# Moved waits, reordered weight-split and attention steps, re-rolled W_OUT loops, and a final sum of squares partly taken on TensorE

A Trainium2 kernel in raw Bass, reviewed for correctness before it was run.

## The reference

~~~python
import jax, jax.numpy as jnp
from jax import lax
import numpy as np
D_MODEL = 2048
BATCH = 1
SEQ = 256
DEPTH = 1
DEC_BATCH = 1
DEC_SEQ = 64
PAST_LEN = 256
CHUNK = 64
D_CONV = 1024
CONV_WIDTH = 31
N_HEADS = 16
HEAD_DIM = 128
D_ATTN = N_HEADS * HEAD_DIM
IDX_HEADS = 16
IDX_DIM = 64
TOPK_MAX = 256
Q_BLOCK = 128
D_FF = -(-8 * D_MODEL // (3 * 256)) * 256
EPS = 1e-6
SPLITS = [D_CONV, D_CONV, D_ATTN, D_ATTN, D_ATTN, IDX_HEADS * IDX_DIM, IDX_DIM, IDX_HEADS, D_MODEL, D_MODEL]
D_IN = sum(SPLITS)
SPLIT_POINTS = [int(p) for p in np.cumsum(SPLITS)[:-1]]
kernel_name = "chunk_causal_conformer_dsa_hybrid_step"
def _rms_norm(x, g):
    xf = x.astype(jnp.float32)
    y = xf * lax.rsqrt(jnp.mean(xf * xf, axis=-1, keepdims=True) + EPS)
    return (y * g.astype(jnp.float32)).astype(x.dtype)
def _layer_norm(x, g, b):
    xf = x.astype(jnp.float32)
    mu = jnp.mean(xf, axis=-1, keepdims=True)
    var = jnp.mean(jnp.square(xf - mu), axis=-1, keepdims=True)
    y = (xf - mu) * lax.rsqrt(var + EPS)
    return (y * g.astype(jnp.float32) + b.astype(jnp.float32)).astype(x.dtype)
def _pre_mix(x, g_mix, w_in, idx_ln_g, idx_ln_b):
    B, T, _ = x.shape
    h = _rms_norm(x, g_mix)
    z = h @ w_in
    a, b, q, k, v, qi, ki, wi, ga, gb = jnp.split(z, SPLIT_POINTS, axis=-1)
    u = a * jax.nn.sigmoid(b)
    q = q.reshape(B, T, N_HEADS, HEAD_DIM)
    k = k.reshape(B, T, N_HEADS, HEAD_DIM)
    v = v.reshape(B, T, N_HEADS, HEAD_DIM)
    qi = qi.reshape(B, T, IDX_HEADS, IDX_DIM)
    ki = _layer_norm(ki, idx_ln_g, idx_ln_b)
    return u, q, k, v, qi, ki, wi, ga, gb
def _depthwise_causal_conv(u_padded, conv_w, conv_b):
    y = lax.conv_general_dilated(
        u_padded, conv_w[:, None, :], window_strides=(1,), padding='VALID',
        dimension_numbers=('NWC', 'WIO', 'NWC'), feature_group_count=D_CONV)
    return y + conv_b
def _sparse_attend(q, qi, wi, qpos, k, v, ki, topk):
    L = k.shape[0]
    kpos = jnp.arange(L, dtype=jnp.int32)
    limit = (qpos // CHUNK + 1) * CHUNK
    admissible = kpos[None, :] < limit[:, None]
    logits = jnp.einsum('qhd,ld->qhl', qi.astype(jnp.float32), ki.astype(jnp.float32)) * (IDX_DIM ** -0.5)
    score = jnp.einsum('qh,qhl->ql', wi.astype(jnp.float32) * (IDX_HEADS ** -0.5), jax.nn.relu(logits))
    score = jnp.where(admissible, score, -jnp.inf)
    _, sel = lax.top_k(score, topk)
    valid = jnp.take_along_axis(admissible, sel, axis=1)
    kg = k[sel]
    vg = v[sel]
    s = jnp.einsum('qhd,qkhd->qhk', q, kg, preferred_element_type=jnp.float32) * (HEAD_DIM ** -0.5)
    s = jnp.where(valid[:, None, :], s, -jnp.inf)
    p = jax.nn.softmax(s, axis=-1)
    o = jnp.einsum('qhk,qkhd->qhd', p.astype(v.dtype), vg)
    return o.reshape(q.shape[0], D_ATTN)
def _prompt_attention(q, qi, wi, k, v, ki):
    B, S = q.shape[0], q.shape[1]
    nb = S // Q_BLOCK
    topk = min(TOPK_MAX, S // 4)
    fold = lambda t: t.reshape((B * nb, Q_BLOCK) + t.shape[2:])
    b_ids = jnp.repeat(jnp.arange(B, dtype=jnp.int32), nb)
    blk_ids = jnp.tile(jnp.arange(nb, dtype=jnp.int32), B)
    def body(item):
        qb, qib, wib, bi, j = item
        qpos = j * Q_BLOCK + jnp.arange(Q_BLOCK, dtype=jnp.int32)
        return _sparse_attend(qb, qib, wib, qpos, k[bi], v[bi], ki[bi], topk)
    o = lax.map(body, (fold(q), fold(qi), fold(wi), b_ids, blk_ids))
    return o.reshape(B, S, D_ATTN)
def _sample_attention(q, qi, wi, k, v, ki, ck, cv, cki):
    P, T = ck.shape[1], q.shape[1]
    topk = min(TOPK_MAX, (P + T) // 4)
    qpos = P + jnp.arange(T, dtype=jnp.int32)
    def body(item):
        qb, qib, wib, kb, vb, kib, ckb, cvb, ckib = item
        return _sparse_attend(qb, qib, wib, qpos,
                              jnp.concatenate([ckb, kb], axis=0),
                              jnp.concatenate([cvb, vb], axis=0),
                              jnp.concatenate([ckib, kib], axis=0), topk)
    return lax.map(body, (q, qi, wi, k, v, ki, ck, cv, cki))
def _post_mix(x, conv_pre, attn_o, ga, gb, conv_ln_g, conv_ln_b, w_conv_out, w_attn_out,
              w_out, g_ffn, w_gate, w_up, w_down):
    c = jax.nn.silu(_layer_norm(conv_pre, conv_ln_g, conv_ln_b)) @ w_conv_out
    a = attn_o @ w_attn_out
    m = jax.nn.sigmoid(ga) * c + jax.nn.sigmoid(gb) * a
    x = x + m @ w_out
    h = _rms_norm(x, g_ffn)
    return x + (jax.nn.silu(h @ w_gate) * (h @ w_up)) @ w_down
def setup_inputs(seed: int = 0) -> dict:
    key = jax.random.key(seed)
    ks = jax.random.split(key, 32)
    f32 = jnp.float32
    nrm = lambda k, shape, s: jax.random.normal(k, shape, f32) * s
    return {
        'x_prompt': nrm(ks[0], (BATCH, SEQ, D_MODEL), 1.0),
        'x_sample': nrm(ks[1], (DEC_BATCH, DEC_SEQ, D_MODEL), 1.0),
        'cache_conv': nrm(ks[2], (DEPTH, DEC_BATCH, CONV_WIDTH - 1, D_CONV), 0.5),
        'cache_k': nrm(ks[3], (DEPTH, DEC_BATCH, PAST_LEN, N_HEADS, HEAD_DIM), 1.0),
        'cache_v': nrm(ks[4], (DEPTH, DEC_BATCH, PAST_LEN, N_HEADS, HEAD_DIM), 1.0),
        'cache_kidx': nrm(ks[5], (DEPTH, DEC_BATCH, PAST_LEN, IDX_DIM), 1.0),
        'g_mix': 1.0 + nrm(ks[6], (DEPTH, D_MODEL), 0.02),
        'w_in': nrm(ks[7], (DEPTH, D_MODEL, D_IN), D_MODEL ** -0.5),
        'conv_w': nrm(ks[8], (DEPTH, CONV_WIDTH, D_CONV), CONV_WIDTH ** -0.5),
        'conv_b': nrm(ks[9], (DEPTH, D_CONV), 0.01),
        'conv_ln_g': 1.0 + nrm(ks[10], (DEPTH, D_CONV), 0.02),
        'conv_ln_b': nrm(ks[11], (DEPTH, D_CONV), 0.01),
        'w_conv_out': nrm(ks[12], (DEPTH, D_CONV, D_MODEL), D_CONV ** -0.5),
        'idx_ln_g': 1.0 + nrm(ks[13], (DEPTH, IDX_DIM), 0.02),
        'idx_ln_b': nrm(ks[14], (DEPTH, IDX_DIM), 0.01),
        'w_attn_out': nrm(ks[15], (DEPTH, D_ATTN, D_MODEL), D_ATTN ** -0.5),
        'w_out': nrm(ks[16], (DEPTH, D_MODEL, D_MODEL), D_MODEL ** -0.5),
        'g_ffn': 1.0 + nrm(ks[17], (DEPTH, D_MODEL), 0.02),
        'w_gate': nrm(ks[18], (DEPTH, D_MODEL, D_FF), D_MODEL ** -0.5),
        'w_up': nrm(ks[19], (DEPTH, D_MODEL, D_FF), D_MODEL ** -0.5),
        'w_down': nrm(ks[20], (DEPTH, D_FF, D_MODEL), D_FF ** -0.5),
        'g_final': 1.0 + nrm(ks[21], (D_MODEL,), 0.02),
    }
def reference(x_prompt, x_sample, cache_conv, cache_k, cache_v, cache_kidx, g_mix, w_in, conv_w,
              conv_b, conv_ln_g, conv_ln_b, w_conv_out, idx_ln_g, idx_ln_b, w_attn_out, w_out,
              g_ffn, w_gate, w_up, w_down, g_final):
    xp, xs = x_prompt, x_sample
    conv_p, k_p, v_p, kidx_p = [], [], [], []
    conv_s, k_s, v_s, kidx_s = [], [], [], []
    for l in range(DEPTH):
        u, q, k, v, qi, ki, wi, ga, gb = _pre_mix(xp, g_mix[l], w_in[l], idx_ln_g[l], idx_ln_b[l])
        u_pad = jnp.pad(u, ((0, 0), (CONV_WIDTH - 1, 0), (0, 0)))
        conv_pre = _depthwise_causal_conv(u_pad, conv_w[l], conv_b[l])
        attn_o = _prompt_attention(q, qi, wi, k, v, ki)
        xp = _post_mix(xp, conv_pre, attn_o, ga, gb, conv_ln_g[l], conv_ln_b[l], w_conv_out[l],
                       w_attn_out[l], w_out[l], g_ffn[l], w_gate[l], w_up[l], w_down[l])
        conv_p.append(u_pad[:, -(CONV_WIDTH - 1):, :])
        k_p.append(k)
        v_p.append(v)
        kidx_p.append(ki)
        u, q, k, v, qi, ki, wi, ga, gb = _pre_mix(xs, g_mix[l], w_in[l], idx_ln_g[l], idx_ln_b[l])
        u_cat = jnp.concatenate([cache_conv[l].astype(u.dtype), u], axis=1)
        conv_pre = _depthwise_causal_conv(u_cat, conv_w[l], conv_b[l])
        attn_o = _sample_attention(q, qi, wi, k, v, ki, cache_k[l], cache_v[l], cache_kidx[l])
        xs = _post_mix(xs, conv_pre, attn_o, ga, gb, conv_ln_g[l], conv_ln_b[l], w_conv_out[l],
                       w_attn_out[l], w_out[l], g_ffn[l], w_gate[l], w_up[l], w_down[l])
        conv_s.append(u_cat[:, -(CONV_WIDTH - 1):, :])
        k_s.append(k)
        v_s.append(v)
        kidx_s.append(ki)
    y_prompt = _rms_norm(xp, g_final)
    y_sample = _rms_norm(xs, g_final)
    return (y_prompt, y_sample,
            jnp.stack(conv_p), jnp.stack(k_p), jnp.stack(v_p), jnp.stack(kidx_p),
            jnp.stack(conv_s), jnp.stack(k_s), jnp.stack(v_s), jnp.stack(kidx_s))
_drawn_inputs = setup_inputs
def setup_inputs(seed=0):
    import zlib
    import numpy as np
    out = dict(_drawn_inputs(seed))
    spreads = {}
    factors = {'conv_b': 7.544,
     'conv_ln_g': 7.059,
     'conv_ln_b': 30.105,
     'idx_ln_g': 7.847,
     'idx_ln_b': 16.452,
     'g_ffn': 3.999,
     'g_final': 7.642}
    for name, (base, spread) in spreads.items():
        noise = np.random.default_rng([zlib.crc32(name.encode()), seed]).standard_normal(out[name].shape)
        drawn = base * np.exp(spread * noise) if base else spread * noise
        out[name] = __import__('jax').numpy.asarray(drawn.astype(out[name].dtype))
    for name, factor in factors.items():
        out[name] = (out[name] * factor).astype(out[name].dtype)
    return out
~~~

## The kernel before

This version passed the check below.

Parts that the change does not touch are left out, as marked.

~~~python
import concourse.bass as bass
from concourse import mybir
from contextlib import ExitStack
class Stream:
    SLOTS = 4
    def __init__(self, before, loops, n):
        self.n, self.loops = n, loops
        self.start = before.start + before.loops * before.n if before else 0
        self.uses0 = [before.uses0[s] + before.loops * before.per_slot(s) if before else 0
                      for s in range(self.SLOTS)]
        self.before = before
    def per_slot(self, s):
        return len(range(s, self.n, self.SLOTS))
    def count(self, i, u):
        return i * self.n + (self.start + u + 1)
    def fills(self, i, u):
        s = u % self.SLOTS
        return i * self.per_slot(s) + (self.uses0[s] + u // self.SLOTS + 1)
    def freed(self, i, u):
        if u >= self.SLOTS:
            return self.count(i, u - self.SLOTS)
        back = []
# ... lines 23 to 44 left out
def chunk_causal_conformer_kernel(nc, a, o):
    f32, f32r = mybir.dt.float32, mybir.dt.float32r
    ALU, ACT = mybir.AluOpType, mybir.ActivationFunctionType
    ds = bass.ds
    _, TP, D = a["x_prompt"].shape
    TS = a["x_sample"].shape[1]
    T = TP + TS
    PAST, H, HD = a["cache_k"].shape[2:5]
    TAPS, DC = a["conv_w"].shape[1:3]
    PAD = TAPS - 1
    DI = a["cache_kidx"].shape[3]
    HI = 16
    DFF = a["w_gate"].shape[2]
    P = 128
    CHUNK = 64
    EPS = 1e-6
    KD, KC, KF = D // P, DC // P, DFF // P
    KFA = 32
    KFB = KF - KFA
    KU, NU = 4, 256
    SK = PAST + TS
    TOP_P, TOP_S = TP // 4, SK // 4
    assert (TP, TS, PAST, CHUNK, HD, DI) == (256, 64, 256, 64, 128, 64) and TOP_P % 8 == 0 and TOP_S % 8 == 0
    C_A, C_B, C_Q = 0, DC, 2 * DC
    C_K, C_V, C_QI = C_Q + D, C_Q + 2 * D, C_Q + 3 * D
    C_KI = C_QI + HI * DI
    C_GA = C_KI + DI + HI
    C_GB = C_GA + D
    NKI = DI + HI
    PAIRS = H // 2
    SCALE = float(HD) ** -0.5
    IDX_SCALE = float(DI) ** -0.5 * float(HI) ** -0.5
    REMOVED, OUTSIDE, IS_REMOVED, BIG = -3.0e38, -1.0e38, -2.0e38, -1.0e30
    ALL_Q = T
    CW = TP + PAD + TS
    UW = PAD + CW
    W_KI = Stream(None, 1, KD // KU)
    W_QI = Stream(W_KI, HI * DI // NU, KD // KU)
    W_CONV = Stream(W_QI, DC // NU, 2 * KD // KU)
    W_HEAD = Stream(W_CONV, PAIRS, 3 * KD // KU)
    W_MERGE = Stream(W_HEAD, D // NU, (3 * KD + KC) // KU)
    W_OUT = Stream(W_MERGE, D // NU // 2, 2 * KD // KU)
    W_UPA = Stream(W_OUT, KFA // 2, 2 * KD // KU)
    W_DNA = Stream(W_UPA, D // NU, KFA // KU)
    W_UPB = Stream(W_DNA, KFB // 2, 2 * KD // KU)
    W_DNB = Stream(W_UPB, D // NU, KFB // KU)
    ACT_EV, DVE_EV, GROUPS = {}, {}, {}
# ... lines 92 to 106 left out
    with ctx:
# ... lines 108 to 126 left out
        NV = 3 * KD + 3 * KC
        vecs = sb("vecs", [P, NV])
        G_MIX, G_FFN, G_FIN = vecs[:, 0:KD], vecs[:, KD:2 * KD], vecs[:, 2 * KD:3 * KD]
        CONV_B, LN_G, LN_B = (vecs[:, 3 * KD + j * KC:3 * KD + (j + 1) * KC] for j in range(3))
# ... lines 131 to 171 left out
        SW = P + TP + SK
        scr = [sb("scr0", [P, SW]), sb("scr1", [P, SW])]
        bias = sb("bias", [P, SW])
        PW = TP + P + 3 * TS
# ... lines 176 to 218 left out
        M = [ctx.enter_context(nc.psum_tensor(f"M{n}", [P, 512], f32)) for n in range(4)]
        T0, T1, S0, S1 = (ctx.enter_context(nc.psum_tensor(n, [P, 512], f32)) for n in ("T0", "T1", "S0", "S1"))
        SET = [M[0:2], M[2:4]]
        X_BANKS = (*M, T0, T1, S0, S1)
        XS_BANKS = (M[2], M[3], T0, M[1], S1, S0)
        NXS = len(XS_BANKS)
        IDX_BANKS = ((S0, S1), (T0, T1))
        IDX_AT = ((0, 1), (2,), (3,))
        def sem(name):
            return ctx.enter_context(nc.semaphore(name))
# ... lines 229 to 264 left out
        HALVES = (slice(0, D // 2), slice(D // 2, D))
        HEAD_STEPS = ("cached keys", "scores 0", "scores 1", "values", "keys", "probs 0", "out 0", "probs 1", "out 1")
        @block.sync
        def _(sp):
            for t in range(2):
                sp.dma_start(x_tok[:, t, :], a["x_prompt"][0, t * P:(t + 1) * P, :]).then_inc(x_in[t], 16)
            sp.dma_start(x_tok[0:TS, 2, :], a["x_sample"][0]).then_inc(x_in[2], 16)
            def load(ph, i, u, w, k, col, n=NU, also_next=False, waited=False):
                s = u % 4
                if ph.freed(i, u) is not None and not waited:
# ... lines 275 to 318 left out
        def _(pool):
            pool.sem_inc(kv_stored, 1)
            nc.gpsimd.memset(ident[:], 0.0).then_inc(consts, 1)
            nc.gpsimd.memset(ones[:], 1.0).then_inc(consts, 1)
            nc.gpsimd.memset(eps[:], EPS).then_inc(consts, 1)
            pool.wait_ge(consts, 3)
# ... lines 325 to 379 left out
            store_kv(PAIRS - 1)
            pool.wait_ge(kv_out, 64 * PAIRS)
            pool.sem_inc(kv_stored, 1)
            pool.wait_ge(conv_tail_out, 32)
        @block.tensor
        def _(pe):
            mm, tr = nc.tensor.matmul, nc.tensor.transpose
            TOK = [(0, 0, P), (1, P, P), (2, TP, TS)]
            def unit(ph, i, u, k0, first, last, banks, hi, lo, n=NU, free=None, part=None):
                s = u % 4
                pe.wait_ge(hi_ready, ph.count(i, u))
                pe.wait_ge(lo_ready, ph.count(i, u))
                if part is not None:
                    pe.wait_ge(*part)
                tiles = [(b, b * P, min(P, n - b * P)) for b in range((n + P - 1) // P)]
                for b, c, m in tiles:
                    if first and free is not None:
                        pe.wait_ge(free[0], free[1](b))
                    for kk in range(KU):
# ... lines 399 to 403 left out
                        mm(out, w_hi[:, s, wc:wc + m], x_lo, start=False, stop=False)
                        done = mm(out, w_lo[:, s, wc:wc + m], x_hi, start=False, stop=stop)
                    if b == len(tiles) - 1:
                        done.then_inc(units_used, 1)
# ... lines 408 to 446 left out
            for u in range(4):
                unit(W_KI, 0, u, KU * u, u == 0, u == 3, [M[0]], h_hi, h_lo, n=NKI, part=(h_ready, 4 * (u + 1)))
                for k in range(4 * u + 9, min(4 * u + 13, KD)):
                    scaled_tile(k)
            def score_index_head(p, hh):
# ... lines 452 to 454 left out
                pe.wait_ge(relu_done, 4 * p + (hh + 1))
                mm(bank0[:, 0:P], q[:, 0:P], kiT[r, 0:P], start=True, stop=True)
                mm(bank0[:, P:P + TP], q[:, P:TP], kiT[r, 0:TP], start=True, stop=True)
                mm(bank1[0:TS, 0:SK], q[:, TP:T], kiT[r, TP:TP + SK], start=True, stop=True).then_inc(idx_scored, 1)
            for u in range(4):
                unit(W_QI, 0, u, KU * u, u == 0, u == 3, SET[1], h_hi, h_lo)
                if u == 0:
                    pe.wait_ge(act_evac, 1)
                    for t, c, n in TOK:
                        done = tr(T0[0:n, t * NKI:(t + 1) * NKI], kiw[0:NKI, c:c + n], ident[0:NKI, 0:NKI])
                    done.then_inc(kiw_T, 1)
            pe.wait_ge(idx_in, 64)
            pe.wait_ge(ki_done, 2)
            for t in range(2):
                tr(T1[:, t * P:(t + 1) * P], ki_tok[:, t, :], ident[:])
                tr(T0[:, t * P:(t + 1) * P], cki_tok[:, t, :], ident[:])
            tr(T0[:, PAST:SK], ki_tok[0:TS, 2, :], ident[0:TS, 0:TS]).then_inc(kiT_done, 1)
            pe.wait_ge(kiT_ready, 2)
            with pe.Fori(1, W_QI.loops) as i:
                for u in range(4):
                    unit(W_QI, i, u, KU * u, u == 0, u == 3, SET[1], h_hi, h_lo,
                         free=(act_evac, lambda b: at(ACT_EV, W_QI, i, b - 1)))
                    if u == 0:
                        pe.wait_ge(act_evac, at(ACT_EV, W_QI, i, 0))
                    for hh in IDX_AT[u] if u < 3 else ():
                        score_index_head(i - 1, hh)
            def conv_units(i, tail=None):
                for u in range(8):
                    g = u // 4
                    free = None
                    if not isinstance(i, int):
                        free = ((act_evac, lambda b: at(ACT_EV, W_CONV, i, b - 1)),
                                (dve_evac, lambda b: at(DVE_EV, W_CONV, i, b - 1)))[g]
# ... lines 488 to 497 left out
            conv_units(0, last_index_heads)
            with pe.Fori(1, W_CONV.loops) as i:
                conv_units(i)
            pe.wait_ge(act_evac, at(ACT_EV, W_HEAD, 0, 0))
            def attend(p, step):
                hh = step in ("scores 1", "probs 1", "out 1")
                b = scr[int(hh)]
                if step == "cached keys":
                    pe.wait_ge(ck_full, 16 * p + 16)
                    pe.wait_ge(o_lo_done, 2 * p + 1)
                    for h in range(2):
                        for t in range(2):
# ... lines 510 to 512 left out
                elif step in ("scores 0", "scores 1"):
                    h = int(hh)
                    pe.wait_ge(t_evac, 9 * p + 1)
                    pe.wait_ge(scored, 2 * p + h + 1)
                    mm(S0[:, 0:P], qT[:, h, 0:P], kT[:, h, 0:P], start=True, stop=True)
                    mm(S0[:, P:P + TP], qT[:, h, P:TP], kT[:, h, 0:TP], start=True, stop=True)
                    mm(S1[0:TS, 0:PAST], qT[:, h, TP:T], ck_T[:, h, :], start=True, stop=True)
                    mm(S1[0:TS, PAST:SK], qT[:, h, TP:T], kT[:, h, TP:T], start=True, stop=True)\
                        .then_inc(scores_done, 1)
                elif step in ("values", "keys"):
# ... lines 523 to 532 left out
                elif step in ("probs 0", "probs 1"):
                    pe.wait_ge(p_ready, 2 * p + hh + 1)
                    pe.wait_ge(t_evac, 9 * p + (7 if hh else 5))
                    pe.wait_ge(o_lo_done, 2 * p + hh + 1)
                    tr(T1[:, 0:P], b[:, 0:P], ident[:])
                    tr(T1[:, P:2 * P], b[:, P:2 * P], ident[:])
# ... lines 539 to 543 left out
                else:
                    h = int(hh)
                    pe.wait_ge(t_evac, 9 * p + (9 if h else 7))
                    pe.wait_ge(cv_full, 16 * p + 16)
                    pe.wait_ge(o_lo_done, 2 * p + h + 1)
                    hc = slice(h * P, (h + 1) * P)
                    out = T0[:, 3 * TS:3 * TS + T]
                    mm(out[:, 0:TP], v_tok[:, 0, hc], pT[:, 0:TP], start=True, stop=False)
                    mm(out[:, P:TP], v_tok[:, 1, hc], pT[:, TP:TP + P], start=False, stop=True)
                    c0 = TP + P
                    mm(out[:, TP:T], cv_tok[:, 0, hc], pT[:, c0:c0 + TS], start=True, stop=False)
                    mm(out[:, TP:T], cv_tok[:, 1, hc], pT[:, c0 + TS:c0 + 2 * TS], start=False, stop=False)
                    mm(out[:, TP:T], v_tok[0:TS, 2, hc], pT[0:TS, c0 + 2 * TS:c0 + 3 * TS], start=False, stop=True)\
                        .then_inc(pv_done, 1)
            pe.sem_inc(pv_done, 1)
# ... lines 559 to 581 left out
            pe.wait_ge(conv_rows_ready, 4)
            with pe.Fori(1, PAIRS) as i:
                def extra(u):
                    if u < len(HEAD_STEPS):
                        if u == 1:
                            pe.wait_ge(act_evac, at(ACT_EV, W_HEAD, i, 0))
                        attend(i - 1, HEAD_STEPS[u])
                head_units(i, extra)
            def merge_units(i, extra=None):
                for u in range(14):
                    g = u // 4
                    free = None
                    if g < 2 and not isinstance(i, int):
                        free = (dve_evac, lambda b: at(DVE_EV, W_MERGE, i, 2 * g + b - 3))
                    if g == 0 and isinstance(i, int):
                        free = (act_evac, lambda b: at(ACT_EV, W_MERGE, 0, b - 1))
                    if g == 1 and isinstance(i, int) and u == 4:
                        pe.wait_ge(centred, 1)
                    if g >= 2:
                        free = (act_evac, lambda b: at(ACT_EV, W_MERGE, i, 2 * (g - 2) + b + 1))
                    hi, lo = ((h_hi, h_lo), (h_hi, h_lo), (o_hi, o_lo), (s_hi, s_lo))[g]
                    part = (o_lo_done, H + 1) if u == 8 else (s_ready, u - 11) if u >= 12 else None
                    last = u in (3, 7, 11, 13)
                    unit(W_MERGE, i, u, KU * (u % 4), u % 4 == 0, last, SET[g % 2], hi, lo, free=free, part=part)
                    if extra is not None:
                        extra(u)
            def last_pair_and_norm(u):
                if u < 6:
                    attend(PAIRS - 1, HEAD_STEPS[u])
                if u == 0:
                    pe.wait_ge(act_evac, at(ACT_EV, W_MERGE, 0, 0))
                    pe.wait_ge(conv_summed, KC + 1)
                    mm(M[2][:, 0:T], ones[:], c_sum[:], start=True, stop=True).then_inc(mean_done, 1)
                if u == 5:
                    pe.wait_ge(squared, 5)
                    pe.wait_ge(scored, H + 1)
                    mm(S0[:, 0:T], ones[:], c_sq[:, 0, :], start=True, stop=True).then_inc(var_done, 1)
                if 5 <= u < 8:
                    attend(PAIRS - 1, HEAD_STEPS[u + 1])
            merge_units(0, last_pair_and_norm)
            with pe.Fori(1, W_MERGE.loops) as i:
                merge_units(i)
            with pe.Fori(0, W_OUT.loops) as i:
                for u in range(8):
                    g = u // 4
                    unit(W_OUT, i, u, KU * (u % 4), u % 4 == 0, u % 4 == 3, SET[g], h_hi, h_lo,
                         free=(dve_evac, lambda b: at(DVE_EV, W_OUT, i, 2 * g + b - 3)),
                         part=(h_ready, KD + u + 1) if g == 0 else None)
            def up_units(up, i, extra=None):
                for u in range(8):
                    g = u // 4
                    unit(up, i, u, KU * (u % 4), u % 4 == 0, u % 4 == 3, SET[g], o_hi, o_lo,
                         free=(dve_evac, lambda b: at(DVE_EV, up, i, 2 * g + b - 3)),
                         part=(h2_ready, KU * (u + 1)) if g == 0 else None)
                    if extra is not None:
                        extra(u)
            def sum_squares(u):
                if u == 1:
                    pe.wait_ge(ssq_added, KD + 2)
                    mm(T0[:, 0:T], ones[:], ssq[:], start=True, stop=True).then_inc(ssq_sum, 1)
            def down_unit(down, i, u, k0, n):
                unit(down, i, u, KU * u, u == 0, u == n - 1, (T0, T1), act_hi, act_lo,
                     free=(dve_evac, lambda b: at(DVE_EV, down, i, b - 1)), part=(act_lo_ready, k0 + KU * (u + 1)))
            up_units(W_UPA, 0, sum_squares)
            with pe.Fori(1, W_UPA.loops) as i:
                up_units(W_UPA, i)
            with pe.Fori(0, W_DNA.loops) as i:
                for u in range(KFA // KU):
                    down_unit(W_DNA, i, u, 0, KFA // KU)
            with pe.Fori(0, W_UPB.loops) as i:
                up_units(W_UPB, i)
            def result_by_token(i):
# ... lines 654 to 658 left out
                    done.then_inc(y_T, 1)
            nb = KFB // KU
            for u in range(nb):
                down_unit(W_DNB, 0, u, KFA, nb)
            with pe.Fori(1, W_DNB.loops) as i:
                for u in range(nb):
                    down_unit(W_DNB, i, u, KFA, nb)
                    if u == 0:
                        result_by_token(i - 1)
            pe.wait_ge(ssq_added, 2 * KD + 2)
            pe.wait_ge(dve_evac, at(DVE_EV, W_DNB, W_DNB.loops, 0))
            for t, c, n in TOK:
                done = mm(T0[0:n, t:t + 1], ssq[:, c:c + n], ones[:, 0:1], start=True, stop=True)
            done.then_inc(y_sum, 1)
            result_by_token(W_DNB.loops - 1)
        @block.scalar
        def _(act):
            act_fn = nc.scalar.activation
            step = Steps()
            act.sem_inc(relu_done, 2)
            act.sem_inc(y_evac, 2)
            def high_half(ph, i, u):
                if u >= ph.n:
                    i, u = i + 1, u - ph.n
# ... lines 683 to 704 left out
            for q in range(2):
                act.wait_ge(x_T, 9 + q)
                act_fn(xT[:, 8 * q:8 * q + 8, TP:T], M[q][:].rearrange("p (k n) -> p k n", n=TS), ACT.Copy)\
                    .then_inc(x_tail_evac, 1)
            high_half(W_KI, 0, 0)
            act.wait_ge(rstd_ready, 1)
            act_fn(x_scaled[:, 1, :], x_tok[:, 1, :], ACT.Copy, scale=stat_r[:, 1:2]).then_inc(x_scaled_act, 1)
# ... lines 712 to 714 left out
            for k in range(KD):
# ... lines 716 to 718 left out
                if k % 4 == 3 and k < KD - 1:
                    high_half(W_KI, 0, k // 4 + 1)
                if k == KD - 2:
                    high_half(W_QI, 0, 0)
            high_half(W_QI, 0, 1)
            act.wait_ge(units_used, W_KI.count(0, 3))
            act_fn(kiw[0:NKI, :], M[0][0:NKI, 0:T], ACT.Copy).then_inc(act_evac, 1)
# ... lines 726 to 733 left out
            BANK = {W_QI: [1], W_CONV: [0, 1], W_HEAD: [0, 1, 0], W_MERGE: [0, 1, 0, 1], W_UPA: [0, 1], W_UPB: [0, 1]}
# ... lines 735 to 748 left out
            act.wait_ge(kiT_done, 1)
            act_fn(kiT[:, 0:TP], T1[:, 0:TP], ACT.Copy).then_inc(kiT_ready, 1)
            act_fn(kiT[:, TP:TP + SK], T0[:, 0:SK], ACT.Copy).then_inc(kiT_ready, 1)
            with act.Fori(1, W_QI.loops) as i:
                step.enter(i, 4, 1)
# ... lines 754 to 770 left out
            def probabilities(p, h):
# ... lines 772 to 777 left out
                act_fn(scr[h][0:TS, P + TP:SW], scr[h][0:TS, P + TP:SW], ACT.Copy, scale=srec[0:TS, h, 2:3])\
                    .then_inc(p_ready, 1)
            def attend(p, u):
                if u == 0:
                    act.wait_ge(ck_T_done, p + 1)
# ... lines 783 to 816 left out
            ATT_STEPS = 6
            for i0 in (0, 1):
                loop = ExitStack()
                i = 0 if i0 == 0 else loop.enter_context(act.Fori(1, PAIRS))
                if i0:
                    step.enter(i, ATT_STEPS, 1)
                for u in range(12):
                    high_half(W_HEAD, i, u + 2)
                    if i0:
                        attend(i - 1, u)
                    if i0 == 0 and u < 2:
                        for half, bank in enumerate(((T0, T1), (S0, S1))[u]):
# ... lines 829 to 836 left out
                        evac(W_HEAD, i, u, g, (qT, kT, vT)[g], ACT.Copy, wait)
                if i0:
                    step.leave(PAIRS - 1)
                loop.close()
            last_merge = W_MERGE.loops - 1
            for i0 in (0, 1, 2):
                loop = ExitStack()
                i = (0, None, last_merge)[i0] if i0 != 1 else loop.enter_context(act.Fori(1, last_merge))
                for u in range(14):
                    high_half(W_MERGE, i, u + 2)
                    if i0 == 0 and u < 6:
                        attend(PAIRS - 1, u)
                    if i0 == 0 and 5 <= u < 8:
                        attend(PAIRS - 1, u + 1)
                    if i0 == 0 and u == 5:
                        act.wait_ge(var_done, 1)
                        act_fn(ln_rstd[:], S0[:, 0:T], ACT.Sqrt, bias=eps[:], scale=1.0 / DC).then_inc(ln_std, 1)
                    if i0 == 0 and u in (8, 9):
                        for c in range(4 * (u - 8), 4 * (u - 8) + 4):
                            act.wait_ge(s_scaled, c + 1)
                            act_fn(c_all[:, c, :], c_all[:, c, :], ACT.Silu, bias=LN_B[:, c:c + 1],
                                   scale=LN_G[:, c:c + 1]).then_inc(s_f_ready, 1)
                        act.wait_ge(s_f_ready, c + 1)
                        act.wait_ge(kv_stored, PAIRS + 1)
                        act_fn(s_hi[:, c - 3:c + 1, :], c_all[:, c - 3:c + 1, :], ACT.Copy).then_inc(s_hi_ready, 1)
                    if u in (3, 7):
# ... lines 863 to 865 left out
                    if i0 == 2 and u in (9, 10, 11):
                        act.wait_ge(units_used, W_MERGE.count(i, 7))
                        act.wait_ge(m_done, 4 * (u - 8))
                        merged_high(u - 9)
                loop.close()
            high_half(W_OUT, 0, 2)
            act.wait_ge(m_done, KD)
            merged_high(3)
            def square(ph, i, b, k, n):
                act.wait_ge(dve_evac, at(DVE_EV, ph, i, n + 1))
                act.wait_ge(ssq_added, k + (1 if ph is W_OUT else KD + 1))
                act_fn(sq[:, b, :], xT[:, ds(k, 1), :], ACT.Square).then_inc(x_squared, 1)
            for i0 in (0, 1):
                loop = ExitStack()
                i = 0 if i0 == 0 else loop.enter_context(act.Fori(1, W_OUT.loops))
                for u in range(8):
                    if i0 or u:
                        high_half(W_OUT, i, u + 2)
                    if u % 4 == 3:
                        for b in range(2):
                            n = 2 * (u // 4) + b
                            square(W_OUT, i, b, i * 4 + n, n)
                            act_fn(o_hi[:, ds(i * 4 + n, 1), :], xT[:, ds(i * 4 + n, 1), :], ACT.Copy,
                                   scale=G_FFN[:, ds(i * 4 + n, 1)]).then_inc(h2_hi_ready, 1)
                loop.close()
            for up, down, nk, k0 in ((W_UPA, W_DNA, KFA, 0), (W_UPB, W_DNB, KFB, KFA)):
                for i0 in (0, 1):
                    if i0 == 0 and up is W_UPB:
                        continue
                    loop = ExitStack()
                    i = 0 if i0 == 0 else loop.enter_context(act.Fori(1 if up is W_UPA else 0, up.loops))
                    for u in range(8):
                        high_half(up, i, u + 2)
                        if i0 == 0 and u == 1:
                            act.wait_ge(ssq_sum, 1)
                            act_fn(rstd[:], T0[:, 0:T], ACT.Sqrt, bias=eps[:], scale=1.0 / D).then_inc(norm_std, 1)
                            act_fn(var[:], T0[:, 0:T], ACT.Copy, scale=1.0 / D, bias=EPS).then_inc(norm_std, 1)
                        if u == 3:
                            for b in range(2):
                                act.wait_ge(dve_evac, at(DVE_EV, up, i, b + 1))
                                act_fn(silu_g[:, b, :], silu_g[:, b, :], ACT.Silu).then_inc(silu_done, 1)
                        if u == 7:
                            for b in range(2):
                                act.wait_ge(dve_evac, at(DVE_EV, up, i, b + 3))
                                act_fn(act_hi[:, ds(i * 2 + b, 1), :], act_f[:, b, :], ACT.Copy)\
                                    .then_inc(act_hi_ready, 1)
                    loop.close()
                n = nk // KU
                if down is W_DNA:
                    with act.Fori(0, down.loops) as i:
                        for u in range(n):
                            high_half(down, i, u + 2)
            def result_rows(i):
                for b in range(2):
# ... lines 920 to 926 left out
            for i0 in (0, 1, 2):
                loop = ExitStack()
                i = (0, None, W_DNB.loops - 1)[i0] if i0 != 1 else loop.enter_context(act.Fori(1, W_DNB.loops - 1))
                if i0 == 1:
                    step.enter(i, 2, 1)
                for u in range(n):
                    if i0 < 2 or u + 2 < n:
                        high_half(W_DNB, i, u + 2)
                    if i0 and u == 0:
                        result_rows(i - 1)
# ... lines 937 to 941 left out
                if i0 == 1:
                    step.leave(W_DNB.loops - 2)
                loop.close()
            act.wait_ge(y_sum, 1)
            act_fn(stat_r[:, 0:2], T0[:, 0:2], ACT.Sqrt, bias=eps[:], scale=1.0 / D).then_inc(y_std, 1)
# ... lines 947 to 953 left out
        def _(dve):
            v = nc.vector
            step = Steps()
            def low_half(ph, i, u):
                if u >= ph.n:
                    i, u = i + 1, u - ph.n
# ... lines 960 to 1028 left out
            ROWS = ((0, P), (1, P), (2, TS))
# ... lines 1030 to 1059 left out
            SPAN = ((0, 0, P, P), (1, P, P, TP), (2, P + TP, TS, SK))
# ... lines 1061 to 1093 left out
            ROUNDS_P, ROUNDS_S = TOP_P // 8 // (last_conv - 1), TOP_S // 8 // (last_conv - 1)
# ... lines 1095 to 1123 left out
            TAPS_AT = [3] * 9 + [2, 2, 0]
# ... lines 1125 to 1147 left out
            CONV_STEPS = 2 + TAPS + 1
            def attend(p, u):
                if u in (2, 3):
                    h = u - 2
# ... lines 1152 to 1165 left out
                if u in (6, 8):
                    h = (u - 6) // 2
                    dve.wait_ge(o_hi_done, 2 * p + h + 1)
                    v.tensor_tensor(o_lo[:, ds(2 * p + h, 1), :], T0[:, 3 * TS:3 * TS + T],
                                    o_hi[:, ds(2 * p + h, 1), :].bitcast(f32), ALU.subtract).then_inc(o_lo_done, 1)
            v.memset(c_sum[:], 0.0).then_inc(conv_summed, 1)
            dve.wait_ge(pads, 1)
            for u in range(12):
                low_half(W_HEAD, 0, u + 2)
                convolve(0, u)
            with dve.Fori(1, PAIRS) as i:
                step.enter(i, CONV_STEPS + 8, 1)
                for u in range(12):
                    low_half(W_HEAD, i, u + 2)
                    attend(i - 1, u)
                    convolve(i, u)
                step.leave(PAIRS - 1)
            for i0 in (0, 1, 2):
                loop = ExitStack()
                i = (0, None, W_MERGE.loops - 1)[i0] if i0 != 1 else loop.enter_context(
                    dve.Fori(1, W_MERGE.loops - 1))
                for u in range(14):
                    low_half(W_MERGE, i, u + 2)
                    if i0 == 0 and u < 6:
                        attend(PAIRS - 1, u)
                    if i0 == 0 and 5 <= u < 8:
                        attend(PAIRS - 1, u + 1)
                    if i0 == 0 and u == 1:
                        dve.wait_ge(mean_done, 1)
                        v.tensor_scalar(ln_rstd[:], M[2][:, 0:T], 1.0 / DC, None, ALU.mult).then_inc(dve_step, 1)
                        dve.wait_ge(dve_step, step.up())
                        for c in range(KC):
                            v.tensor_tensor(c_all[:, c, :], c_all[:, c, :], ln_rstd[:], ALU.subtract)\
                                .then_inc(centred, 1)
                    if i0 == 0 and u == 6:
                        dve.wait_ge(ln_std, 1)
                        v.tensor_scalar(ln_var[:], S0[:, 0:T], 1.0 / DC, EPS, ALU.mult, ALU.add).then_inc(dve_step, 1)
                        step.up()
                        newton(ln_rstd[:], ln_var[:], c_sq[:, 0, :]).then_inc(dve_step, 1)
                        dve.wait_ge(dve_step, step.up())
                    if i0 == 0 and u in (6, 7):
                        for c in range(4 * (u - 6), 4 * (u - 6) + 4):
                            v.tensor_tensor(c_all[:, c, :], c_all[:, c, :], ln_rstd[:], ALU.mult).then_inc(s_scaled, 1)
                    if i0 == 0 and u in (9, 10):
                        c = 4 * (u - 9)
                        dve.wait_ge(s_hi_ready, u - 8)
                        v.tensor_tensor(s_lo[:, c:c + 4, :], c_all[:, c:c + 4, :], s_hi[:, c:c + 4, :].bitcast(f32),
                                        ALU.subtract).then_inc(s_ready, 1)
                    if u == 11:
                        for b in range(2):
                            dve.wait_ge(act_evac, at(ACT_EV, W_MERGE, i, 3 + b))
# ... lines 1217 to 1221 left out
                for b in range(2):
# ... lines 1223 to 1226 left out
                    v.tensor_tensor(m_all[:, ds(2 * i + b, 1), :], m_tmp[:, b, :], m_tmp2[:, b, :], ALU.add)\
                        .then_inc(m_done, 1)
                loop.close()
            low_half(W_OUT, 0, 2)
            merged_low(3)
            def add_square(k, b):
                dve.wait_ge(x_squared, k + 1)
                dve.wait_ge(ssq_added, k + 2)
                v.tensor_tensor(ssq[:], ssq[:], sq[:, b, :], ALU.add).then_inc(ssq_added, 1)
            def add_to_x(ph, i, u, g, k, bank, b):
                group_tile(ph, i, u, g, b)
                v.tensor_tensor(xT[:, ds(k, 1), :], bank[:, 0:T], xT[:, ds(k, 1), :], ALU.add).then_inc(dve_evac, 1)
            v.memset(ssq[:], 0.0).then_inc(dve_step, 1)
            dve.wait_ge(dve_step, step.up())
            for i0 in (0, 1):
                loop = ExitStack()
                i = 0 if i0 == 0 else loop.enter_context(dve.Fori(1, W_OUT.loops))
                for u in range(8):
                    if i0 or u:
                        low_half(W_OUT, i, u + 2)
                    g = u // 4
                    if u % 4 == 3:
                        for b in range(2):
                            add_to_x(W_OUT, i, u, g, 4 * i + (2 * g + b), SET[g][b], b)
                        for b in range(2):
                            k = 4 * i + (2 * g + b)
                            add_square(k, b)
                            dve.wait_ge(h2_hi_ready, k + 1)
                            v.scalar_tensor_tensor(out=o_lo[:, ds(k, 1), :], in0=xT[:, ds(k, 1), :],
                                                   scalar=G_FFN[:, ds(k, 1)], in1=o_hi[:, ds(k, 1), :].bitcast(f32),
                                                   op0=ALU.mult, op1=ALU.subtract).then_inc(h2_ready, 1)
                loop.close()
            for up, down, nk, k0 in ((W_UPA, W_DNA, KFA, 0), (W_UPB, W_DNB, KFB, KFA)):
                for i0 in (0, 1):
                    if i0 == 0 and up is W_UPB:
                        continue
                    loop = ExitStack()
                    first = 1 if up is W_UPA else 0
                    i = 0 if i0 == 0 else loop.enter_context(dve.Fori(first, up.loops))
                    if i0:
                        step.enter(i, 2, first)
                    for u in range(8):
                        low_half(up, i, u + 2)
                        if i0 == 0 and u == 1:
                            dve.wait_ge(norm_std, 2)
                            newton(rstd[:], var[:], sq[:, 0, :]).then_inc(dve_step, 1)
                            dve.wait_ge(dve_step, step.up())
                        if u == 3:
                            for b in range(2):
                                group_tile(up, i, 3, 0, b)
                                v.tensor_tensor(silu_g[:, b, :], M[b][:, 0:T], rstd[:], ALU.mult)\
                                    .then_inc(dve_evac, 1)
# ... lines 1279 to 1294 left out
                    if i0:
                        step.leave(up.loops - first)
                    loop.close()
                n = nk // KU
                if down is W_DNA:
                    with dve.Fori(0, down.loops) as i:
                        for u in range(n):
                            low_half(down, i, u + 2)
                        for b in range(2):
                            add_to_x(down, i, n - 1, 0, 2 * i + b, (T0, T1)[b], b)
            v.memset(ssq[:], 0.0).then_inc(dve_step, 1)
            dve.wait_ge(dve_step, step.up())
            for i0 in (0, 1, 2):
                loop = ExitStack()
                i = (0, None, W_DNB.loops - 1)[i0] if i0 != 1 else loop.enter_context(dve.Fori(1, W_DNB.loops - 1))
                for u in range(n):
                    if i0 < 2 or u + 2 < n:
                        low_half(W_DNB, i, u + 2)
                for b in range(2):
                    add_to_x(W_DNB, i, n - 1, 0, 2 * i + b, (T0, T1)[b], b)
                for b in range(2):
                    k = 2 * i + b
                    add_square(k + KD, b)
                    if i0:
                        dve.wait_ge(y_T, 2 * i + (b - 1))
                    v.tensor_scalar(y_c[:, b, :], xT[:, ds(k, 1), :], G_FIN[:, ds(k, 1)], None, ALU.mult)\
                        .then_inc(y_ready, 1)
                loop.close()
            dve.wait_ge(y_std, 2)
            v.tensor_scalar(stat_v[:, 0:2], T0[:, 0:2], 1.0 / D, EPS, ALU.mult, ALU.add).then_inc(dve_step, 1)
            step.up()
            v.tensor_scalar(stat_v[0:TS, 2:3], T0[0:TS, 2:3], 1.0 / D, EPS, ALU.mult, ALU.add).then_inc(dve_step, 1)
# ... lines 1327 to 1334 left out
_INS = ["x_prompt", "x_sample", "cache_conv", "cache_k", "cache_v", "cache_kidx", "g_mix", "w_in", "conv_w",
        "conv_b", "conv_ln_g", "conv_ln_b", "w_conv_out", "idx_ln_g", "idx_ln_b", "w_attn_out", "w_out",
        "g_ffn", "w_gate", "w_up", "w_down", "g_final"]
def kernel(**inputs):
    import numpy as np
    import concourse.bacc as bacc
    from concourse.bass_utils import run_bass_kernel_spmd
    nc = bacc.Bacc("TRN2", target_bir_lowering=False, num_devices=1)
    arrays, a = {}, {}
    for name in _INS:
        x = np.ascontiguousarray(inputs[name])
        arrays[f"in_{name}"] = x
        a[name] = nc.dram_tensor(f"in_{name}", x.shape, mybir.dt.from_np(x.dtype), kind="ExternalInput").ap()
# ... lines 1348 to 1357 left out
    o = {n: nc.dram_tensor(f"out_{n}", s, mybir.dt.float32, kind="ExternalOutput").ap() for n, s in shapes.items()}
# ... lines 1359 to 1362 left out
~~~

## The change

The change removes stalls between phases. PE waits for the transposed index keys and the last attention head only where they are used. ACT and DVE reorder some last-pair attention work around the weight splits. Their peeled W_OUT loops become single loops that prepare the third weight unit of the next trip early, across the boundary into W_UPA as well. At the tail, the last two squared tiles are no longer added into `ssq` on DVE, and PE accumulates `ssq`, `sq[:, 0]` and `sq[:, 1]` in PSUM instead.

~~~diff
--- before.py
+++ after.py
@@ -468,14 +468,14 @@
             for t in range(2):
                 tr(T1[:, t * P:(t + 1) * P], ki_tok[:, t, :], ident[:])
                 tr(T0[:, t * P:(t + 1) * P], cki_tok[:, t, :], ident[:])
             tr(T0[:, PAST:SK], ki_tok[0:TS, 2, :], ident[0:TS, 0:TS]).then_inc(kiT_done, 1)
-            pe.wait_ge(kiT_ready, 2)
             with pe.Fori(1, W_QI.loops) as i:
                 for u in range(4):
                     unit(W_QI, i, u, KU * u, u == 0, u == 3, SET[1], h_hi, h_lo,
                          free=(act_evac, lambda b: at(ACT_EV, W_QI, i, b - 1)))
                     if u == 0:
+                        pe.wait_ge(kiT_ready, 2)
                         pe.wait_ge(act_evac, at(ACT_EV, W_QI, i, 0))
                     for hh in IDX_AT[u] if u < 3 else ():
                         score_index_head(i - 1, hh)
             def conv_units(i, tail=None):
@@ -599,9 +599,9 @@
                         pe.wait_ge(centred, 1)
                     if g >= 2:
                         free = (act_evac, lambda b: at(ACT_EV, W_MERGE, i, 2 * (g - 2) + b + 1))
                     hi, lo = ((h_hi, h_lo), (h_hi, h_lo), (o_hi, o_lo), (s_hi, s_lo))[g]
-                    part = (o_lo_done, H + 1) if u == 8 else (s_ready, u - 11) if u >= 12 else None
+                    part = (o_lo_done, H + 1) if u == 11 else (s_ready, u - 11) if u >= 12 else None
                     last = u in (3, 7, 11, 13)
                     unit(W_MERGE, i, u, KU * (u % 4), u % 4 == 0, last, SET[g % 2], hi, lo, free=free, part=part)
                     if extra is not None:
                         extra(u)
@@ -664,12 +664,15 @@
                 for u in range(nb):
                     down_unit(W_DNB, i, u, KFA, nb)
                     if u == 0:
                         result_by_token(i - 1)
-            pe.wait_ge(ssq_added, 2 * KD + 2)
+            pe.wait_ge(ssq_added, 2 * KD)
             pe.wait_ge(dve_evac, at(DVE_EV, W_DNB, W_DNB.loops, 0))
+            pe.wait_ge(x_squared, 2 * KD)
             for t, c, n in TOK:
-                done = mm(T0[0:n, t:t + 1], ssq[:, c:c + n], ones[:, 0:1], start=True, stop=True)
+                mm(T0[0:n, t:t + 1], ssq[:, c:c + n], ones[:, 0:1], start=True, stop=False)
+                mm(T0[0:n, t:t + 1], sq[:, 0, c:c + n], ones[:, 0:1], start=False, stop=False)
+                done = mm(T0[0:n, t:t + 1], sq[:, 1, c:c + n], ones[:, 0:1], start=False, stop=True)
             done.then_inc(y_sum, 1)
             result_by_token(W_DNB.loops - 1)
         @block.scalar
         def _(act):
@@ -842,10 +845,12 @@
             for i0 in (0, 1, 2):
                 loop = ExitStack()
                 i = (0, None, last_merge)[i0] if i0 != 1 else loop.enter_context(act.Fori(1, last_merge))
                 for u in range(14):
+                    if i0 == 0 and u == 5:
+                        attend(PAIRS - 1, u)
                     high_half(W_MERGE, i, u + 2)
-                    if i0 == 0 and u < 6:
+                    if i0 == 0 and u < 5:
                         attend(PAIRS - 1, u)
                     if i0 == 0 and 5 <= u < 8:
                         attend(PAIRS - 1, u + 1)
                     if i0 == 0 and u == 5:
@@ -874,29 +879,29 @@
             def square(ph, i, b, k, n):
                 act.wait_ge(dve_evac, at(DVE_EV, ph, i, n + 1))
                 act.wait_ge(ssq_added, k + (1 if ph is W_OUT else KD + 1))
                 act_fn(sq[:, b, :], xT[:, ds(k, 1), :], ACT.Square).then_inc(x_squared, 1)
-            for i0 in (0, 1):
-                loop = ExitStack()
-                i = 0 if i0 == 0 else loop.enter_context(act.Fori(1, W_OUT.loops))
+            with act.Fori(0, W_OUT.loops) as i:
                 for u in range(8):
-                    if i0 or u:
+                    if u:
                         high_half(W_OUT, i, u + 2)
                     if u % 4 == 3:
                         for b in range(2):
+                            if u == 7 and b == 1:
+                                high_half(W_OUT, i, 10)
                             n = 2 * (u // 4) + b
                             square(W_OUT, i, b, i * 4 + n, n)
                             act_fn(o_hi[:, ds(i * 4 + n, 1), :], xT[:, ds(i * 4 + n, 1), :], ACT.Copy,
                                    scale=G_FFN[:, ds(i * 4 + n, 1)]).then_inc(h2_hi_ready, 1)
-                loop.close()
             for up, down, nk, k0 in ((W_UPA, W_DNA, KFA, 0), (W_UPB, W_DNB, KFB, KFA)):
                 for i0 in (0, 1):
                     if i0 == 0 and up is W_UPB:
                         continue
                     loop = ExitStack()
                     i = 0 if i0 == 0 else loop.enter_context(act.Fori(1 if up is W_UPA else 0, up.loops))
                     for u in range(8):
-                        high_half(up, i, u + 2)
+                        if i0 or u:
+                            high_half(up, i, u + 2)
                         if i0 == 0 and u == 1:
                             act.wait_ge(ssq_sum, 1)
                             act_fn(rstd[:], T0[:, 0:T], ACT.Sqrt, bias=eps[:], scale=1.0 / D).then_inc(norm_std, 1)
                             act_fn(var[:], T0[:, 0:T], ACT.Copy, scale=1.0 / D, bias=EPS).then_inc(norm_std, 1)
@@ -1184,12 +1189,14 @@
                 loop = ExitStack()
                 i = (0, None, W_MERGE.loops - 1)[i0] if i0 != 1 else loop.enter_context(
                     dve.Fori(1, W_MERGE.loops - 1))
                 for u in range(14):
+                    if i0 == 0 and u == 7:
+                        attend(PAIRS - 1, 8)
                     low_half(W_MERGE, i, u + 2)
                     if i0 == 0 and u < 6:
                         attend(PAIRS - 1, u)
-                    if i0 == 0 and 5 <= u < 8:
+                    if i0 == 0 and 5 <= u < 7:
                         attend(PAIRS - 1, u + 1)
                     if i0 == 0 and u == 1:
                         dve.wait_ge(mean_done, 1)
                         v.tensor_scalar(ln_rstd[:], M[2][:, 0:T], 1.0 / DC, None, ALU.mult).then_inc(dve_step, 1)
@@ -1202,10 +1209,10 @@
                         v.tensor_scalar(ln_var[:], S0[:, 0:T], 1.0 / DC, EPS, ALU.mult, ALU.add).then_inc(dve_step, 1)
                         step.up()
                         newton(ln_rstd[:], ln_var[:], c_sq[:, 0, :]).then_inc(dve_step, 1)
                         dve.wait_ge(dve_step, step.up())
-                    if i0 == 0 and u in (6, 7):
-                        for c in range(4 * (u - 6), 4 * (u - 6) + 4):
+                    if i0 == 0 and u in (7, 8):
+                        for c in range(4 * (u - 7), 4 * (u - 7) + 4):
                             v.tensor_tensor(c_all[:, c, :], c_all[:, c, :], ln_rstd[:], ALU.mult).then_inc(s_scaled, 1)
                     if i0 == 0 and u in (9, 10):
                         c = 4 * (u - 9)
                         dve.wait_ge(s_hi_ready, u - 8)
@@ -1237,26 +1244,25 @@
                 group_tile(ph, i, u, g, b)
                 v.tensor_tensor(xT[:, ds(k, 1), :], bank[:, 0:T], xT[:, ds(k, 1), :], ALU.add).then_inc(dve_evac, 1)
             v.memset(ssq[:], 0.0).then_inc(dve_step, 1)
             dve.wait_ge(dve_step, step.up())
-            for i0 in (0, 1):
-                loop = ExitStack()
-                i = 0 if i0 == 0 else loop.enter_context(dve.Fori(1, W_OUT.loops))
+            with dve.Fori(0, W_OUT.loops) as i:
                 for u in range(8):
-                    if i0 or u:
+                    if u:
                         low_half(W_OUT, i, u + 2)
                     g = u // 4
                     if u % 4 == 3:
                         for b in range(2):
                             add_to_x(W_OUT, i, u, g, 4 * i + (2 * g + b), SET[g][b], b)
                         for b in range(2):
+                            if u == 7 and b == 1:
+                                low_half(W_OUT, i, 10)
                             k = 4 * i + (2 * g + b)
                             add_square(k, b)
                             dve.wait_ge(h2_hi_ready, k + 1)
                             v.scalar_tensor_tensor(out=o_lo[:, ds(k, 1), :], in0=xT[:, ds(k, 1), :],
                                                    scalar=G_FFN[:, ds(k, 1)], in1=o_hi[:, ds(k, 1), :].bitcast(f32),
                                                    op0=ALU.mult, op1=ALU.subtract).then_inc(h2_ready, 1)
-                loop.close()
             for up, down, nk, k0 in ((W_UPA, W_DNA, KFA, 0), (W_UPB, W_DNB, KFB, KFA)):
                 for i0 in (0, 1):
                     if i0 == 0 and up is W_UPB:
                         continue
@@ -1265,9 +1271,10 @@
                     i = 0 if i0 == 0 else loop.enter_context(dve.Fori(first, up.loops))
                     if i0:
                         step.enter(i, 2, first)
                     for u in range(8):
-                        low_half(up, i, u + 2)
+                        if i0 or u:
+                            low_half(up, i, u + 2)
                         if i0 == 0 and u == 1:
                             dve.wait_ge(norm_std, 2)
                             newton(rstd[:], var[:], sq[:, 0, :]).then_inc(dve_step, 1)
                             dve.wait_ge(dve_step, step.up())
@@ -1313,9 +1320,10 @@
                 for b in range(2):
                     add_to_x(W_DNB, i, n - 1, 0, 2 * i + b, (T0, T1)[b], b)
                 for b in range(2):
                     k = 2 * i + b
-                    add_square(k + KD, b)
+                    if i0 < 2:
+                        add_square(k + KD, b)
                     if i0:
                         dve.wait_ge(y_T, 2 * i + (b - 1))
                     v.tensor_scalar(y_c[:, b, :], xT[:, ds(k, 1), :], G_FIN[:, ds(k, 1)], None, ALU.mult)\
                         .then_inc(y_ready, 1)
~~~

## The check

The check is the build for the chip, then a run in the instruction-level simulator with its race detector on. The run must end, and the outputs must be finite and agree with the reference within bounds. The ways it can end:

A. it passes
B. a data race: two accesses to the same memory (SBUF, PSUM or DRAM) that nothing orders, a PSUM bank conflict among them
C. a semaphore race: a wait that different increments can meet, or an increment or clear that is not ordered with a wait and can change what the wait sees
D. deadlock or hang: instructions wait on each other for ever, whether the build finds the cycle, the simulator stops, or the run times out
E. NaN or inf turns up in an output or on the way
F. wrong values: finite, but they differ from the reference by more than the check allows
G. a read of memory that was never written or still holds another tile's data, or an access out of bounds
H. the build refuses the kernel: no space, an operand or instruction that the hardware rules do not allow, or a check of the builder such as low-precision accumulation
I. the chip stops the program with an error

## The review, before the run

**Least trusted: the last W_DNB trip on DVE.** With `W_DNB.loops` = 8, the trip `i0 == 2` has i = 7 and k = 14, 15.
- DVE issues `add_to_x` for b = 0 and b = 1. These write `xT[:, 14, :]` and `xT[:, 15, :]` and increment `dve_evac`.
- It then issues `v.tensor_scalar(y_c[:, b, :], xT[:, ds(k, 1), :], G_FIN...)`, which reads those tiles.

Before the change, `add_square(k + KD, b)` stood between them. Its `dve.wait_ge(x_squared, k + 1)` had a second effect. ACT increments `x_squared` only after `act.wait_ge(dve_evac, at(DVE_EV, ph, i, n + 1))`, so the wait also proved that the DVE write of `xT` had completed. `if i0 < 2:` now drops it.

The one wait left is `dve.wait_ge(y_T, 2 * i + (b - 1))`, with values 13 and 14. Those come from `result_by_token(6)`, which PE issues after unit (7, 0) and before unit (7, 2), so ahead of these adds. By its calls, `group_tile` concerns PE's result, and its b = 1 call precedes the second add. No visible wait orders DVE's write of `xT` before DVE's read.

The Trainium skill's VectorE page says program order and the drain do not make a same-engine read-after-write safe. The kernel treats it so elsewhere: `dve.wait_ge(dve_step, step.up())` after the `ssq` memset, `dve.wait_ge(ssq_added, k + 2)` before each add, and ACT's own wait on `s_f_ready`. The intervening add may keep the values right, but the detector looks for a wait.

**Final sum counts: safe.** DVE's first add needs `ssq_added` ≥ 2 and raises it to 3, so add j leaves j + 3. The last remaining add, j = 2·KD − 3, leaves 2·KD, which is what PE waits for. ACT's last square needs k + KD + 1 = 2·KD, also reached. `x_squared` reaches 2·KD, so PE's reads of both `sq` halves are ordered.

**PSUM groups in T0: safe.** The three columns run one after another, each start / middle / stop. A later start clears bits, not finished data. The `dve_evac` wait covers T0's earlier readers, and `y_sum` is on the last matmul.

**W_OUT re-roll: safe.** n = 8, so `high_half(W_OUT, i, 10)` becomes (i + 1, 2).
- On the last trip that has the same `count` and `fills` as W_UPA (0, 2), which both engines now skip through `if i0 or u`.
- Trip 0 still gets unit 2 from the calls before the loop.
- At u = 7, ACT does square b=0, the `o_hi` copy, then split 10. DVE does its b=0 work, then the low half. There is no cycle.
- A register index from 0 is already used with W_DNA. `freed` is partly hidden; a previous-trip count at i = 0 would only wait for W_MERGE's end.

**`o_lo_done` at u == 11: safe.** Units 8–10 read heads 0–11. PE's "out 1" step already waited for 16, which covers heads 0–14. Unit 11 waits for 17.

**`kiT_ready` move: safe.** Unit 0 writes only M[2] and M[3] and does not read `kiT`. The wait still precedes every `score_index_head`.

**Merge reorder: no cycle found.**
- DVE's `attend(PAIRS - 1, 8)` needs PE's step 8, which follows unit 7, whose low half was made at u = 5.
- `s_scaled` 1–4 come at DVE u = 7 and 5–8 at u = 8. ACT needs them at u = 8 and 9; DVE needs `s_hi_ready` at u = 9 and 10.
- ACT's `attend(5)` now precedes split 7. It would hang if it needed DVE work behind low half 7 or PE work behind unit 7. That code is partly hidden, so some doubt stays.

**Numerics and types:** fp32 sums in another order; nothing suspicious.

A 11%, B 76%, C 2%, D 6%, E 1%, F 2%, G 1%, H 1%, I 0%.

Forecast: B.

## The result

The version failed with a data race.

~~~text
RaceCondition: Single-core race (core 0)
READ(xT_49) without proper synchronization with prior op WRITE(xT_49) which is DVE instruction #1567, but this READ is only synchronized with DVE instructions through #1566.
Prior Instruction I-8060 : DVE TensorTensor wait:S[first_done]>=136 out=[dt.float32@xT_49_set+4480:[[5120, 128], [1, 320]]] in=[dt.float32@T0_set:[[512, 128], [1, 320]], dt.float32@xT_49_set+4480:[[5120, 128], [1, 320]]] op=AluOpType.add  update:S[dve_evac]++1
Current Instruction I-8064 : DVE TensorScalarPtr wait:S[y_T]>=13 out=[dt.float32@act_f_118_set:[[640, 128], [1, 320]]] in=[dt.float32@xT_49_set+4480:[[5120, 128], [1, 320]], dt.float32@vecs_57_set+46:[[72, 128], [1, 1]]] op0=AluOpType.mult reverse0=False op1=AluOpType.bypass reverse1=False apply_transpose=False is_tensor_scalar_addr=False is_scalar_tensor_tensor=False is_tensor_tensor_scan=False negate_second_output=False  update:S[y_ready]++1
~~~

## The repair

A later version passed the same check. Against the failing version:

~~~diff
--- before.py
+++ after.py
@@ -1317,18 +1317,20 @@
                 for u in range(n):
                     if i0 < 2 or u + 2 < n:
                         low_half(W_DNB, i, u + 2)
                 for b in range(2):
                     add_to_x(W_DNB, i, n - 1, 0, 2 * i + b, (T0, T1)[b], b)
                 for b in range(2):
                     k = 2 * i + b
                     if i0 < 2:
                         add_square(k + KD, b)
+                    else:
+                        dve.wait_ge(dve_evac, at(DVE_EV, W_DNB, i, b + 1))
                     if i0:
                         dve.wait_ge(y_T, 2 * i + (b - 1))
                     v.tensor_scalar(y_c[:, b, :], xT[:, ds(k, 1), :], G_FIN[:, ds(k, 1)], None, ALU.mult)\
                         .then_inc(y_ready, 1)
                 loop.close()
             dve.wait_ge(y_std, 2)
             v.tensor_scalar(stat_v[:, 0:2], T0[:, 0:2], 1.0 / D, EPS, ALU.mult, ALU.add).then_inc(dve_step, 1)
             step.up()
             v.tensor_scalar(stat_v[0:TS, 2:3], T0[0:TS, 2:3], 1.0 / D, EPS, ALU.mult, ALU.add).then_inc(dve_step, 1)
~~~

## Why

**The fault.** The edit put DVE's call `add_square(k + KD, b)` under `if i0 < 2:`, so the last W_DNB trip no longer runs it. That trip is `i0 == 2`, with i = `W_DNB.loops - 1` = 7 and k = 14 and 15. On DVE the trip, after its one `low_half` call, now issues, in code order:

1. `add_to_x` for b = 0, which writes `xT[:, 14, :]` and increments `dve_evac`.
2. `add_to_x` for b = 1, which writes `xT[:, 15, :]`.
3. `dve.wait_ge(y_T, 13)`, then `v.tensor_scalar(y_c[:, 0, :], xT[:, 14, :], G_FIN...)`.
4. `dve.wait_ge(y_T, 14)`, then the same for k = 15.

The message fits step 1 against step 3. A row of `xT` is 320 floats, so `xT_49_set+4480` is tile 4480 / 320 = 14. `vecs_57_set+46` is G_FIN column 46 - 32 = 14. `wait:S[y_T]>=13` is 2 * 7 + (0 - 1). So I-8060 is the add of k = 14 and I-8064 is the multiply of k = 14.

**Why no wait orders them.** In the earlier code `add_square` began with `dve.wait_ge(x_squared, k + 1)`. ACT increments `x_squared` in `square`, after `act.wait_ge(dve_evac, at(DVE_EV, ph, i, n + 1))`. So the wait reached back through ACT to the finished add on DVE. It was written to protect `sq`, but it also ordered `xT`. The edit moved that trip's `sq` reads to PE, and PE received its own `pe.wait_ge(x_squared, 2 * KD)`. DVE's read of `xT` received nothing in exchange.

The `y_T` wait cannot stand in. Values 13 and 14 come from `result_by_token(6)`, which PE issues after unit (7, 0) and before units (7, 1) and (7, 2). The add belongs to the group that ends with unit (7, 2), since `KFB // KU` = 3. The value waited for therefore exists before the add can start. That wait serves the reuse of `y_c`.

**The repair.** The two added lines are the whole repair:

`else:` / `dve.wait_ge(dve_evac, at(DVE_EV, W_DNB, i, b + 1))`

`dve_evac` is incremented by the add itself through `.then_inc(dve_evac, 1)`, so the wait proves that the write has completed. With b + 1 the first multiply waits for the first add and the second multiply for the second. Both adds stand earlier in DVE's order, so the wait cannot block itself. This is a cure: it supplies the missing order directly, without the detour through ACT. The `i0 < 2` branch stays as it was, because `add_square` still orders those trips.

No other line differs between the failing and the passing version. The W_OUT re-roll, the moved `kiT_ready` and `o_lo_done` waits, the merge reordering and the three-matmul sum in PSUM are all still in the version that passed. None of them caused this failure.

**Not settled.** The message names only k = 14. The read of k = 15 lacks a wait in the same way, but no run shows it reported. Which instruction #1566 is cannot be counted from the lines shown. The body of `at`, and ACT's call of `square` in W_DNB, are in parts left out. Whether the failing version's values would have been correct was not run.

## On a chip

Probably little harm in practice, but nothing guarantees it. The Trainium skill's VectorE page reports stale same-engine reads on trn2 when no semaphore stands between two consecutive DVE ops, and reports that one intervening DVE op removed them; here the b = 1 add stands between the write and the read of tile 14. That measurement used other operand shapes, and this kernel was not run on a chip.

## The review in hindsight

The review named the cause and the letter. The deciding step was to ask what else the dropped call had been doing: "Its `dve.wait_ge(x_squared, k + 1)` had a second effect." It then worked out the remaining wait, "with values 13 and 14", and placed `result_by_token(6)` in PE's order "before unit (7, 2), so ahead of these adds". The tool's `S[y_T]>=13` and offset 4480 match that trip and tile.

It also kept apart two questions, whether the values might come out right because of the intervening add, and whether the detector would see an order. That kept it from passing the version on the strength of program order. Its remaining doubt, a deadlock in the merge reorder, did not occur: that code is unchanged in the version that passed. No real flaw stands out.

## What to carry to other kernels

When a step is removed from a loop or from its last trip, list every wait inside it and ask which later accesses relied on that wait, not only the buffer it was written for. An order can run through another engine, as here from DVE to ACT and back. Program order on VectorE does not make a read after a write safe, so a same-engine consumer needs a wait that cannot pass before the producer has completed, or an explicit drain between the two. For any wait that remains, check that its value is reached only after the write in question; a count met by earlier work does not order that write.
